# A change to a kernel

A Trainium2 kernel in Tile. Each change is traced through the code before it is run; then its result is given, and at the end why.

## The inputs

From the reference program:

~~~python
D_MODEL = 1024
BATCH = 1
SEQ = 512
DEPTH = 2
N_MIXERS = 4
N_META = 16
Q_BLOCK = 128
EPS = 1e-6
POOL_WINDOWS = (2, 4, 8, 16)
N_POOL_GROUPS = len(POOL_WINDOWS)
POOL_GROUP = D_MODEL // N_POOL_GROUPS
N_HEADS = 16
HEAD_DIM = D_MODEL // N_HEADS
MLA_HEADS = 16
MLA_Q_RANK = 384
MLA_KV_RANK = 256
MLA_NOPE = 64
MLA_ROPE = 32
MLA_V = 64
ROPE_THETA = 10000.0
D_FF = ((-(-8 * D_MODEL // 3) + 255) // 256) * 256
kernel_name = "hybrid_pool_sb_mla_fox_trunk"
_drawn_inputs = setup_inputs
def setup_inputs(seed: int = 0) -> dict:
    key = jax.random.key(seed)
    ks = jax.random.split(key, 24)
    f32 = jnp.float32
    def w(k, shape, fan_in):
        return jax.random.normal(k, shape, f32) * (fan_in ** -0.5)
    def gain(k, shape):
        return 1.0 + 0.02 * jax.random.normal(k, shape, f32)
    nA, nB, nC, nD = (_n_layers_of(m) for m in range(N_MIXERS))
    D = D_MODEL
    return {
        "x": jax.random.normal(ks[0], (BATCH, SEQ, D), f32),
        "meta": jax.random.normal(ks[1], (N_META, D), f32),
        "norm_mix": gain(ks[2], (DEPTH, D)),
        "norm_ffn": gain(ks[3], (DEPTH, D)),
        "pool_w": w(ks[4], (nA, N_POOL_GROUPS, POOL_GROUP, POOL_GROUP), POOL_GROUP),
        "pool_scale": gain(ks[5], (nA, D)),
        "sb_w_qkv": w(ks[6], (nB, D, 3 * N_HEADS * HEAD_DIM), D),
        "sb_w_o": w(ks[7], (nB, N_HEADS * HEAD_DIM, D), N_HEADS * HEAD_DIM),
        "mla_w_down": w(ks[8], (nC, D, MLA_Q_RANK + MLA_KV_RANK + MLA_ROPE), D),
        "mla_q_norm": gain(ks[9], (nC, MLA_Q_RANK)),
        "mla_kv_norm": gain(ks[10], (nC, MLA_KV_RANK)),
        "mla_w_uq": w(ks[11], (nC, MLA_Q_RANK, MLA_HEADS * (MLA_NOPE + MLA_ROPE)), MLA_Q_RANK),
        "mla_w_ukv": w(ks[12], (nC, MLA_KV_RANK, MLA_HEADS * (MLA_NOPE + MLA_V)), MLA_KV_RANK),
        "mla_w_o": w(ks[13], (nC, MLA_HEADS * MLA_V, D), MLA_HEADS * MLA_V),
        "fox_w_qkvf": w(ks[14], (nD, D, 3 * N_HEADS * HEAD_DIM + N_HEADS), D),
        "fox_b_f": 2.0 + 0.5 * jax.random.normal(ks[15], (nD, N_HEADS), f32),
        "fox_w_o": w(ks[16], (nD, N_HEADS * HEAD_DIM, D), N_HEADS * HEAD_DIM),
        "ffn_w_gate": w(ks[17], (DEPTH, D, D_FF), D),
        "ffn_w_up": w(ks[18], (DEPTH, D, D_FF), D),
        "ffn_w_down": w(ks[19], (DEPTH, D_FF, D), D_FF),
        "final_norm": gain(ks[20], (D,)),
    }
def setup_inputs(seed=0):
    import zlib
    import numpy as np
    out = dict(_drawn_inputs(seed))
    spreads = {}
    factors = {'norm_mix': 2.948, 'norm_ffn': 3.562, 'pool_scale': 3.461, 'final_norm': 2.946}
    for name, (base, spread) in spreads.items():
        noise = np.random.default_rng([zlib.crc32(name.encode()), seed]).standard_normal(out[name].shape)
        drawn = base * np.exp(spread * noise) if base else spread * noise
        out[name] = __import__('jax').numpy.asarray(drawn.astype(out[name].dtype))
    for name, factor in factors.items():
        out[name] = (out[name] * factor).astype(out[name].dtype)
    return out
~~~

## The kernel

This version passes the check below.

~~~python
from contextlib import ExitStack
import concourse.bass as bass
import concourse.tile as tile
from concourse import mybir
from concourse._compat import with_exitstack
F32 = mybir.dt.float32
F32R = mybir.dt.float32r
BF16 = mybir.dt.bfloat16
AF = mybir.ActivationFunctionType
ALU = mybir.AluOpType
P = 128
D = 1024
KC = D // P
SEQ = 512
META = 16
L = SEQ + META
HALF = L // 2
NH = 16
HD = 64
FF = 2816
NF = FF // P
EPS = 1e-6
WINDOWS = (2, 4, 8, 16)
BAND = 272
BOFF = 16
ROUNDS = ((0, 4), (4, 8), (8, 12), (12, 16), (16, 20), (20, 22))
NA = 1
BLK_OFF = (0, 144, 416, 832)
STRIP = 1360
LAST = (143, 415, 831, 1359)
def f32(ap):
    return ap.bitcast(F32)
@with_exitstack
def trunk(ctx: ExitStack, tc: tile.TileContext, x, meta, norm_mix, norm_ffn, pool_w, pool_scale, w_qkv, w_o,
          w_gate, w_up, w_down, final_norm, c_ident, c_band, c_mband, c_mask, out):
    nc = tc.nc
    const = ctx.enter_context(tc.tile_pool(name="const", bufs=1))
    main = ctx.enter_context(tc.tile_pool(name="main", bufs=1))
    small = ctx.enter_context(tc.tile_pool(name="small", bufs=2))
    psum = ctx.enter_context(tc.tile_pool(name="psum", bufs=1, space=bass.MemoryType.PSUM))
    turn = [0]
    NBLK = 29
    def blk(name, dt=F32, n=L):
        return main.tile([P, n], dt, tag="blk", name=name, bufs=NBLK)
    def ps(name, kind=None):
        if kind is None:
            kind = ("a" * NA + "b" * (4 - NA))[turn[0] % 4]
            turn[0] += 1
        return psum.tile([P, 2, 512], F32, tag="ps" + kind, name=name, bufs={"a": NA, "b": 4 - NA}[kind])
    def h2(t):
        return t.rearrange("p (a b) -> p a b", a=2)
    def wraw(src, name, eng=None):
        n, m = src.shape[1], src.shape[2]
        raw = main.tile([P, n * m], F32, tag="wraw", name=name, bufs=3)
        v = raw.rearrange("p (a b) -> p a b", a=n)
        (eng or nc.sync).dma_start(out=v, in_=src)
        return v
    def wsplit(v, name):
        n, m = v.shape[1], v.shape[2]
        hi = main.tile([P, n * m], F32R, tag="whi", name=name + "h", bufs=4)
        lo = main.tile([P, n * m], F32R, tag="wlo", name=name + "l", bufs=4)
        hv = hi.rearrange("p (a b) -> p a b", a=n)
        lv = lo.rearrange("p (a b) -> p a b", a=n)
        nc.scalar.copy(hv, v)
        nc.vector.tensor_tensor(out=lv, in0=v, in1=f32(hv), op=ALU.subtract)
        return hv, lv
    class Cols:
        def __init__(self, src, name, n=2):
            self.src, self.name, self.n, self.c = src, name, n, -1
        def unit(self, c):
            if c // self.n != self.c:
                self.c = c // self.n
                w = self.n * P
                self.raw = wraw(self.src[:, self.c * w:(self.c + 1) * w].rearrange("(k p) f -> p k f", p=P),
                                f"{self.name}r{self.c}")
            o = (c % self.n) * P
            return wsplit(self.raw[:, :, o:o + P], f"{self.name}{c}")
    def mm3(outs, wh, wl, xh, xl, start, stop, more=False):
        for i, (w, xx) in enumerate(((wh, xh), (wh, xl), (wl, xh))):
            for o, sl in outs:
                nc.tensor.matmul(o, lhsT=w, rhs=xx[:, sl], start=start and i == 0, stop=stop and i == 2,
                                 skip_group_check=more)
    AB = (slice(0, HALF), slice(HALF, L))
    TOK = slice(META, L)
    def ab(pt):
        return [(pt[:, 0, :HALF], AB[0]), (pt[:, 1, :HALF], AB[1])]
    ident = const.tile([P, P], F32, name="ident")
    identb = const.tile([P, P], BF16, name="identb")
    ones = const.tile([P, P], F32, name="ones")
    maskb = const.tile([P, 144], BF16, name="maskb")
    epst = const.tile([P, 1], F32, name="epst")
    gains = const.tile([P, 48], F32, name="gains")
    nc.vector.memset(ones, 1.0)
    nc.vector.memset(epst, EPS)
    hT = [blk(f"h{c}") for c in range(KC)]
    def rstd_of(ss, n, name, scale=1.0 / D):
        v = small.tile([P, 8], F32, tag="rsv", name=name + "v")[:, :n]
        r = small.tile([P, 8], F32, tag="rsr", name=name + "r")[:, :n]
        t = small.tile([P, 8], F32, tag="rst", name=name + "t")[:, :n]
        nc.vector.tensor_scalar(v, ss, scale, EPS, op0=ALU.mult, op1=ALU.add)
        nc.scalar.activation(t, v, AF.Sqrt)
        nc.vector.reciprocal(r, t)
        nc.vector.tensor_tensor(out=t, in0=r, in1=r, op=ALU.mult)
        nc.vector.tensor_tensor(out=t, in0=t, in1=v, op=ALU.mult)
        nc.vector.tensor_scalar(t, t, -0.5, 1.5, op0=ALU.mult, op1=ALU.add)
        nc.vector.tensor_tensor(out=r, in0=r, in1=t, op=ALU.mult)
        return r
    STARTS = (0, 128, 256, 384, 400)
    def norm_parts(gcol, name):
        uh, ul = [], []
        for c in range(KC):
            a, b = blk(f"{name}uh{c}", F32R), blk(f"{name}ul{c}", F32R)
            g = gains[:, gcol + c:gcol + c + 1]
            nc.scalar.activation(a, hT[c], AF.Copy, scale=g)
            nc.vector.scalar_tensor_tensor(b, hT[c], g, f32(a), op0=ALU.mult, op1=ALU.subtract)
            uh.append(a)
            ul.append(b)
        acc = blk(name + "acc")
        for c in range(KC):
            if c == 0:
                nc.scalar.activation(acc, hT[c], AF.Square)
            else:
                sq = blk(f"{name}sq{c}")
                nc.scalar.activation(sq, hT[c], AF.Square)
                nc.vector.tensor_tensor(out=acc, in0=acc, in1=sq, op=ALU.add)
        return uh, ul, acc
    def norm_bcast(acc, name, kind):
        pb = ps(name + "pb", kind)
        pss = pb[:, 1, 64:72]
        for j, s in enumerate(STARTS):
            nc.tensor.matmul(pss[:, j:j + 1], lhsT=acc[:, s:s + P], rhs=ones[:, 0:1], start=True, stop=True)
        ss = small.tile([P, 8], F32, tag="rss", name=name + "ss")[:, :5]
        nc.vector.tensor_copy(ss, pss[:, 0:5])
        r = rstd_of(ss, 5, name)
        for j, s in enumerate(STARTS):
            dg = small.tile([P, P], F32, tag="dg", name=name + "dg")
            nc.vector.tensor_scalar(dg, ident, r[:, j:j + 1], None, op0=ALU.mult)
            lo = s if j < 4 else 512
            n = P if j < 4 else META
            o = pb[:, 0, lo:lo + n] if j < 4 else pb[:, 1, 0:n]
            nc.tensor.matmul(o, lhsT=ones, rhs=dg[:, lo - s:lo - s + n], start=True, stop=True)
        rb = blk(name + "rb")
        nc.vector.tensor_copy(rb[:, 0:512], pb[:, 0, :])
        nc.vector.tensor_copy(rb[:, 512:L], pb[:, 1, 0:META])
        return rb
    with tc.tile_pool(name="start", bufs=1) as sp:
        nc.scalar.activation(sp.tile([P, 1], F32, name="warm"), epst, AF.Sqrt)
        xt = [sp.tile([P, D], F32, name=f"x{i}") for i in range(4)]
        mt = sp.tile([META, D], F32, name="mt")
        band_raw = sp.tile([P, 4 * BAND], F32, name="bandr")
        mband = sp.tile([META, 4, 32], F32, name="mband")
        grow = sp.tile([48, P], F32, name="grow")
        mask_raw = sp.tile([P, 144], F32, name="maskr")
        pwr = main.tile([P, 2, 4, 256], F32, tag="wraw", name="pwr", bufs=3)
        for i in range(4):
            nc.sync.dma_start(out=xt[i], in_=x[0, i * P:(i + 1) * P, :])
            if i == 0:
                nc.scalar.dma_start(out=mt, in_=meta)
                nc.scalar.dma_start(out=ident, in_=c_ident)
        nc.sync.dma_start(out=band_raw, in_=c_band)
        for i, (r0, src) in enumerate(((0, norm_mix), (16, norm_ffn), (32, pool_scale))):
            nc.scalar.dma_start(out=grow[r0:r0 + src.shape[0] * KC], in_=src.rearrange("l (c p) -> (l c) p", p=P))
        nc.scalar.dma_start(out=grow[40:48], in_=final_norm.rearrange("(c p) -> c p", p=P))
        nc.scalar.dma_start(out=mband, in_=c_mband)
        nc.scalar.dma_start(out=mask_raw, in_=c_mask)
        for k in range(2):
            nc.sync.dma_start(out=pwr[:, k], in_=pool_w[0, :, k * P:(k + 1) * P, :].rearrange("g p d -> p g d"))
        band = sp.tile([P, 4 * BAND], F32R, name="band")
        ahs, als = [], []
        def token_norm(t, n, name, on_act):
            ss = sp.tile([P, 1], F32, name=name + "s")
            sq = sp.tile([P, D], F32, name="sqj", bufs=2)
            if on_act:
                nc.scalar.activation(sq[:n], t, AF.Square, accum_out=ss[:n])
            else:
                nc.vector.scalar_tensor_tensor(sq[:n], t, 1.0, t, op0=ALU.mult, op1=ALU.mult, accum_out=ss[:n])
            v = sp.tile([P, 1], F32, name=name + "v")
            r = sp.tile([P, 1], F32, name=name + "r")
            q = sp.tile([P, 1], F32, name=name + "q")
            nc.vector.tensor_scalar(v[:n], ss[:n], 1.0 / D, EPS, op0=ALU.mult, op1=ALU.add)
            nc.scalar.activation(q[:n], v[:n], AF.Sqrt)
            nc.vector.reciprocal(r[:n], q[:n])
            nc.vector.tensor_scalar(q[:n], r[:n], r[:n], v[:n], op0=ALU.mult, op1=ALU.mult)
            nc.vector.tensor_scalar(q[:n], q[:n], -0.5, 1.5, op0=ALU.mult, op1=ALU.add)
            nc.vector.tensor_tensor(out=r[:n], in0=r[:n], in1=q[:n], op=ALU.mult)
            return r
        for i in range(4):
            r = token_norm(xt[i], P, f"tn{i}", i % 2 == 0)
            ah = sp.tile([P, D], F32R, name=f"ah{i}")
            al = sp.tile([P, D], F32R, name=f"al{i}")
            nc.scalar.activation(ah, xt[i], AF.Copy, scale=r)
            nc.vector.scalar_tensor_tensor(al, xt[i], r, f32(ah), op0=ALU.mult, op1=ALU.subtract)
            ahs.append(ah)
            als.append(al)
            if i == 0:
                r = token_norm(mt, META, "tnm", True)
                am = sp.tile([META, D], F32, name="am")
                nc.vector.tensor_scalar(am, mt, r[:META], None, op0=ALU.mult)
        nc.vector.tensor_copy(band, band_raw)
        pg = ps("pgain")
        nc.tensor.transpose(pg[:, 0, 0:48], grow, ident[0:48, 0:48])
        nc.vector.tensor_copy(gains, pg[:, 0, 0:48])
        ph, pl = [], []
        for c in range(KC):
            g = c // 2
            cs = slice(c * P, (c + 1) * P)
            pp = ps(f"pool{c}")
            def bsl(off, n):
                o = g * BAND + BOFF + off
                return band[:, o:o + n]
            def mm2(o, i, off, n, start, stop):
                nc.tensor.matmul(o, lhsT=ahs[i][:, cs], rhs=bsl(off, n), start=start, stop=False)
                nc.tensor.matmul(o, lhsT=als[i][:, cs], rhs=bsl(off, n), start=False, stop=stop)
            mm2(pp[:, 0, 0:HALF], 0, -META, HALF, True, False)
            nc.tensor.matmul(pp[:, 0, 0:32], lhsT=am[:, cs], rhs=mband[:, g, :], start=False, stop=False)
            mm2(pp[:, 0, 144:HALF], 1, 0, 120, False, True)
            mm2(pp[:, 1, 0:HALF], 2, HALF - 272, HALF, True, False)
            mm2(pp[:, 1, 0:24], 1, 120, 24, False, False)
            mm2(pp[:, 1, 136:HALF], 3, 0, 128, False, True)
            a, b = blk(f"ph{c}", F32R), blk(f"pl{c}", F32R)
            gc = gains[:, c:c + 1]
            nc.scalar.activation(h2(a), pp[:, :, :HALF], AF.Copy, scale=gc)
            nc.vector.scalar_tensor_tensor(h2(b), pp[:, :, :HALF], gc, f32(h2(a)), op0=ALU.mult, op1=ALU.subtract)
            ph.append(a)
            pl.append(b)
            if c < 2:
                if c == 0:
                    pws = []
                pws.append(wsplit(pwr[:, c], f"pw{c}"))
        nc.vector.tensor_copy(identb, ident)
        nc.vector.tensor_copy(maskb, mask_raw)
        for c in range(KC):
            g, d = c // 2, c % 2
            cs = slice(c * P, (c + 1) * P)
            pt = ps(f"xT{c}")
            nc.tensor.transpose(pt[:, 0, 0:META], mt[:, cs], ident[0:META, 0:META])
            for i in range(3):
                nc.tensor.transpose(pt[:, 0, META + i * P:META + (i + 1) * P], xt[i][:, cs], ident)
            nc.tensor.transpose(pt[:, 1, 0:P], xt[3][:, cs], ident)
            pm = ps(f"mix{c}")
            for k in range(2):
                ds = slice(d * P, (d + 1) * P)
                mm3(ab(pm), pws[k][0][:, g, ds], pws[k][1][:, g, ds], ph[2 * g + k], pl[2 * g + k], k == 0, k == 1)
            nc.scalar.copy(hT[c][:, 0:400], pt[:, 0, 0:400])
            nc.scalar.copy(hT[c][:, 400:L], pt[:, 1, 0:P])
            nc.vector.scalar_tensor_tensor(h2(hT[c]), pm[:, :, :HALF], gains[:, 32 + c:33 + c], h2(hT[c]),
                                           op0=ALU.mult, op1=ALU.add)
    def ffn(layer, gcol, after=None):
        full = layer == 0
        t0 = 0 if full else META
        n = (L - t0) // 2
        nt = 2 * n
        tok = slice(t0, L)
        halves = (slice(t0, t0 + n), slice(t0 + n, L))
        sh = (lambda t: t.rearrange("p (a b) -> p a b", a=2))
        rows = {"gate": w_gate[layer], "up": w_up[layer], "down": w_down[layer]}
        raws = {}
        def raw_gu(kind, f):
            if f % 2 == 0:
                raws[kind] = wraw(rows[kind][:, f * P:(f + 2) * P].rearrange("(k p) f -> p k f", p=P),
                                  f"r{kind}{layer}_{f}")
            return raws[kind][:, :, (f % 2) * P:(f % 2 + 1) * P]
        def down(r, c, hid):
            f0, f1 = ROUNDS[r]
            nf = f1 - f0
            if c % 4 == 0:
                raws["down"] = wraw(rows["down"][f0 * P:f1 * P, c * P:(c + 4) * P].rearrange("(k p) f -> p k f", p=P),
                                    f"rd{layer}_{r}_{c}")
            dh, dl = wsplit(raws["down"][:, :, (c % 4) * P:(c % 4 + 1) * P], f"wd{layer}_{r}_{c}")
            if full:
                pd = ps(f"pd{r}_{c}")
                o = [(pd[:, i, :n], slice(i * n, (i + 1) * n)) for i in range(2)]
                dv, hv = pd[:, :, :n], sh(hT[c])
            else:
                if c % 2 == 0:
                    raws["pd"] = ps(f"pd{r}_{c}")
                dv, hv = raws["pd"][:, c % 2, :], hT[c][:, tok]
                o = [(dv, slice(0, nt))]
            for j in range(nf):
                mm3(o, dh[:, j, :], dl[:, j, :], hid[j][0], hid[j][1], j == 0, j == nf - 1)
            nc.vector.tensor_tensor(out=hv, in0=dv, in1=hv, op=ALU.add)
        with tc.tile_pool(name=f"ffn{layer}", bufs=1) as fp:
            def wk(name):
                return fp.tile([P, HALF], F32, tag="wk", name=name, bufs=8)[:, :n]
            def split_hid(f, hd):
                hh, hl = blk(f"hh{f}", F32R)[:, :nt], blk(f"hl{f}", F32R)[:, :nt]
                nc.scalar.copy(hh, hd)
                nc.vector.tensor_tensor(out=hl, in0=hd, in1=f32(hh), op=ALU.subtract)
                return hh, hl
            def plain(f):
                parts = [wsplit(raw_gu(kind, f), f"w{kind}{f}") for kind in ("gate", "up")]
                if full:
                    pts = [ps(f"pg{f}", "b"), ps(f"pu{f}", "b")]
                    outs = [[(t[:, i, :n], halves[i]) for i in range(2)] for t in pts]
                    vals = [t[:, :, :n] for t in pts]
                    v = sh
                else:
                    t = ps(f"pgu{f}", "b")
                    outs = [[(t[:, i, :], tok)] for i in range(2)]
                    vals = [t[:, i, :] for i in range(2)]
                    v = lambda t: t
                for o, (wh, wl) in zip(outs, parts):
                    for k in range(KC):
                        mm3(o, wh[:, k, :], wl[:, k, :], uh[k], ul[k], k == 0, k == KC - 1)
                if f == 0:
                    fst.append(norm_bcast(acc, f"fb{layer}", "a"))
                rb = fst[0]
                g, sg, u = blk(f"g{f}")[:, :nt], blk(f"sg{f}")[:, :nt], blk(f"u{f}")[:, :nt]
                nc.vector.tensor_tensor(out=v(g), in0=vals[0], in1=v(rb[:, tok]), op=ALU.mult)
                nc.scalar.activation(sg, g, AF.Sigmoid)
                nc.vector.tensor_tensor(out=v(u), in0=vals[1], in1=v(rb[:, tok]), op=ALU.mult)
                nc.vector.tensor_tensor(out=g, in0=g, in1=sg, op=ALU.mult)
                nc.vector.tensor_tensor(out=u, in0=g, in1=u, op=ALU.mult)
                return split_hid(f, u)
            xh = [fp.tile([P, 4, HALF], F32R, name=f"xh{i}")[:, :, :n] for i in range(7)]
            xl = [fp.tile([P, 4, HALF], F32R, name=f"xl{i}")[:, :, :n] for i in range(7)]
            def operands():
                rb = fst[0]
                for m in range(4):
                    xn = []
                    for c in (m, m + 4):
                        t = blk(f"xn{c}")
                        nc.vector.scalar_tensor_tensor(t[:, tok], hT[c][:, tok], gains[:, gcol + c:gcol + c + 1],
                                                       rb[:, tok], op0=ALU.mult, op1=ALU.mult)
                        xn.append(t)
                    b11, b12, b21, b22 = [t[:, s] for t in xn for s in halves]
                    t1, t2, t3, t4 = [wk(f"t{i}") for i in range(4)]
                    for o, a, b in ((t1, b12, b11), (t2, b22, t1), (t3, b22, b12), (t4, b21, t2)):
                        nc.vector.tensor_tensor(out=o, in0=a, in1=b, op=ALU.subtract)
                    for i, o in enumerate((b11, t2, t1, b21, t3, b22, t4)):
                        nc.scalar.copy(xh[i][:, m, :], o)
                        nc.vector.tensor_tensor(out=xl[i][:, m, :], in0=o, in1=f32(xh[i][:, m, :]), op=ALU.subtract)
            def strassen(f):
                g, u = raw_gu("gate", f), raw_gu("up", f)
                a11, a12, a21, a22 = g[:, 0:4], g[:, 4:8], u[:, 0:4], u[:, 4:8]
                s21 = fp.tile([P, 8, P], F32, tag="sums", name="s21", bufs=3)
                s34 = fp.tile([P, 8, P], F32, tag="sums", name="s34", bufs=3)
                s2, s1, s3, s4 = s21[:, 0:4], s21[:, 4:8], s34[:, 0:4], s34[:, 4:8]
                for o, a, b, op in ((s1, a21, a22, ALU.add), (s2, s1, a11, ALU.subtract), (s3, a11, a21, ALU.subtract),
                                    (s4, a12, s2, ALU.subtract)):
                    nc.gpsimd.tensor_tensor(out=o, in0=a, in1=b, op=op)
                w = []
                for i, src in enumerate((g, s21, s34, a22)):
                    wh, wl = wsplit(src, f"ws{f}_{i}")
                    w += [(wh[:, j:j + 4], wl[:, j:j + 4]) for j in range(0, src.shape[1], 4)]
                wa11, wa12, ws2, ws1, ws3, ws4, wa22 = w
                pab, pc = ps(f"pab{f}"), ps(f"pc{f}")
                pa, pb, pc = pab[:, 0, :n], pab[:, 1, :n], pc[:, 0, :n]
                def prod(o, w, i, start):
                    for k in range(4):
                        mm3([(o, slice(0, n))], w[0][:, k, :], w[1][:, k, :], xh[i][:, k, :], xl[i][:, k, :],
                            start and k == 0, k == 3, not start)
                def keep(o, name):
                    t = wk(name)
                    nc.scalar.copy(t, o)
                    return t
                prod(pa, wa11, 0, True)
                m1 = keep(pa, "m1")
                prod(pb, ws2, 1, True)
                m6 = keep(pb, "m6")
                prod(pc, ws1, 2, True)
                m5 = keep(pc, "m5")
                prod(pa, wa12, 3, False)
                prod(pb, ws3, 4, False)
                m67 = keep(pb, "m67")
                prod(pc, ws4, 5, False)
                prod(pb, wa22, 6, False)
                g, sg, u = blk(f"g{f}")[:, :nt], blk(f"sg{f}")[:, :nt], blk(f"u{f}")[:, :nt]
                a, b = slice(0, n), slice(n, nt)
                tt = nc.vector.tensor_tensor
                nc.scalar.activation(sg[:, a], pa, AF.Sigmoid)
                tt(out=g[:, a], in0=pa, in1=sg[:, a], op=ALU.mult)
                tt(out=m6, in0=m6, in1=m1, op=ALU.add)
                tt(out=g[:, b], in0=pc, in1=m6, op=ALU.add)
                nc.scalar.activation(sg[:, b], g[:, b], AF.Sigmoid)
                tt(out=u[:, a], in0=pb, in1=m1, op=ALU.add)
                tt(out=m67, in0=m67, in1=m1, op=ALU.add)
                tt(out=u[:, b], in0=m67, in1=m5, op=ALU.add)
                tt(out=g[:, b], in0=g[:, b], in1=sg[:, b], op=ALU.mult)
                tt(out=u, in0=g, in1=u, op=ALU.mult)
                return split_hid(f, u)
            uh, ul, acc = norm_parts(gcol, f"f{layer}")
            fst = []
            prev = None
            for r, (f0, f1) in enumerate(ROUNDS):
                hid = []
                for f in range(f0, f1):
                    hid.append(plain(f) if f < 2 else strassen(f))
                    if f == 1:
                        operands()
                    if prev is not None:
                        per = KC // (f1 - f0)
                        for c in range((f - f0) * per, (f - f0 + 1) * per):
                            down(r - 1, c, prev)
                prev = hid
        done = after() if after is not None else lambda c: None
        for c in range(KC):
            down(len(ROUNDS) - 1, c, prev)
            done(c)
    ffn(0, 16)
    with tc.tile_pool(name="att", bufs=1) as ap:
        uh, ul, acc = norm_parts(8, "an")
        estrip = ap.tile([P, STRIP], BF16, name="estrip")
        nc.gpsimd.memset(estrip, 0.0)
        for c in LAST:
            nc.gpsimd.memset(estrip[:, c:c + 1], 1.0)
        cq, ck, cv = (Cols(w_qkv[0, :, i * D:(i + 1) * D], n, 1) for i, n in enumerate(("wq", "wk", "wv")))
        rbs = []
        def proj(p):
            res = []
            for i, cw in enumerate((cq, ck, cv)):
                wh, wl = cw.unit(p)
                pp = ps(f"pj{p}_{i}", "a")
                for k in range(KC):
                    mm3(ab(pp), wh[:, k, :], wl[:, k, :], uh[k], ul[k], k == 0, k == KC - 1)
                if not rbs:
                    rb = norm_bcast(acc, "ab", "b")
                    r8 = blk("r8")
                    nc.vector.tensor_scalar(r8, rb, HD ** -0.5, None, op0=ALU.mult)
                    rbs.extend((r8, rb, rb))
                f = blk(f"qf{p}_{i}")
                nc.vector.tensor_tensor(out=h2(f), in0=pp[:, :, :HALF], in1=h2(rbs[i]), op=ALU.mult)
                if i < 2:
                    a, b = (ap.tile([P, L], F32R, tag="qk", name=f"qk{p}_{i}{n}", bufs=6) for n in "hl")
                    nc.scalar.copy(a, f)
                    nc.vector.tensor_tensor(out=b, in0=f, in1=f32(a), op=ALU.subtract)
                    res.append((a, b))
                else:
                    pv = ps(f"pv{p}", "b")
                    for t in range(4):
                        nc.tensor.transpose(pv[:, 0, t * P:(t + 1) * P], f[:, META + t * P:META + (t + 1) * P], ident)
                    nc.tensor.transpose(pv[0:META, 1, 0:P], f[:, 0:META], ident)
                    vv = ap.tile([P, 5, 2, 2, HD], F32R, tag="vv", name=f"vv{p}", bufs=2)
                    for n, sl, src in ((P, slice(0, 4), pv[:, 0, :].rearrange("p (t h d) -> p t h d", t=4, h=2)),
                                       (META, slice(4, 5), pv[0:META, 1, 0:P].rearrange("p (t h d) -> p t h d", t=1, h=2))):
                        nc.scalar.copy(vv[:n, sl, :, 0, :], src)
                        nc.vector.tensor_tensor(out=vv[:n, sl, :, 1, :], in0=src, in1=f32(vv[:n, sl, :, 0, :]),
                                                op=ALU.subtract)
                    res.append(vv)
            return res
        def scores(p, hd, q, k):
            hs = slice(hd * HD, (hd + 1) * HD)
            sg = ap.tile([P, STRIP], F32, tag="sg", name=f"sg{p}{hd}", bufs=2)
            kp = ap.tile([P, STRIP], F32, tag="kp", name=f"kp{p}{hd}", bufs=2)
            t1, t2 = ps(f"z1{p}{hd}", "b"), ps(f"z2{p}{hd}", "b")
            regions = ([(0, t1[:, 0, 0:144], 0, 144), (1, t1[:, 0, 144:416], 0, 272), (2, t1[:, 1, 0:416], 0, 416)],
                       [(3, t2[:, 0, 0:HALF], 0, HALF), (3, t2[:, 1, 0:HALF], HALF, L)])
            diag = {0: t1[:, 0, 16:144], 1: t1[:, 0, 288:416], 2: t1[:, 1, 272:416], 3: t2[:, 1, 136:264]}
            for tz, regs in zip((t1, t2), regions):
                for i, o, k0, k1 in regs:
                    qs = slice(META + i * P, META + (i + 1) * P)
                    last = k1 >= META + (i + 1) * P
                    for j, (a, b) in enumerate(((0, 0), (0, 1), (1, 0))):
                        nc.tensor.matmul(o, lhsT=q[a][hs, qs], rhs=k[b][hs, k0:k1], start=j == 0,
                                         stop=j == 2 and not last)
                    if last:
                        dgo = diag[i]
                        nc.tensor.matmul(dgo, lhsT=identb, rhs=maskb[:, 0:dgo.shape[1]], start=False, stop=True)
                n = 416 if tz is t1 else HALF
                o = 0 if tz is t1 else 832
                src = tz[:, :, 0:n]
                for dst, s in ((kp, -1.0), (sg, 1.0)):
                    nc.scalar.activation(dst[:, o:o + 2 * n].rearrange("p (a b) -> p a b", a=2), src, AF.Sigmoid, scale=s)
            nc.vector.tensor_tensor_scan(kp[:, ::-1], kp[:, ::-1], estrip[:, ::-1], 1.0, op0=ALU.mult, op1=ALU.max)
            nc.vector.tensor_tensor(out=sg[:, 0:STRIP - 1], in0=sg[:, 0:STRIP - 1], in1=kp[:, 1:STRIP], op=ALU.mult)
            return sg
        def attend(p, hd, sg, vv, of):
            def tr(o, i, t, n=P):
                c0 = BLK_OFF[i] + (0 if t == 0 else META + (t - 1) * P)
                nc.tensor.transpose(o, sg[:, c0:c0 + n], ident)
            p1, p2 = ps(f"t1{p}{hd}", "b"), ps(f"t2{p}{hd}", "b")
            for i in range(4):
                tr(p1[:, 0, i * P:(i + 1) * P], i, 1)
            for i in range(1, 4):
                tr(p1[:, 1, (i - 1) * P:i * P], i, 2)
            tr(p1[:, 1, 384:512], 3, 4)
            for i in range(2, 4):
                tr(p2[:, 0, (i - 2) * P:(i - 1) * P], i, 3)
            for i in range(4):
                tr(p2[0:META, 1, i * P:(i + 1) * P], i, 0, META)
            a1 = [ap.tile([P, 2, 512], F32R, tag="a1", name=f"a1{p}{hd}{n}", bufs=3) for n in "hl"]
            a2 = [ap.tile([P, 256], F32R, tag="a2", name=f"a2{p}{hd}{n}", bufs=2) for n in "hl"]
            a0 = [ap.tile([META, 512], F32R, tag="a0", name=f"a0{p}{hd}{n}", bufs=2) for n in "hl"]
            for (a, b), src in ((a1, p1), (a2, p2[:, 0, 0:256]), (a0, p2[0:META, 1, :])):
                nc.scalar.copy(a, src)
                nc.vector.tensor_tensor(out=b, in0=src, in1=f32(a), op=ALU.subtract)
            po = ps(f"po{p}{hd}", "b")
            parts = ((0, [x_[:, 0, :] for x_ in a1], 0), (1, [x_[:, 1, 0:384] for x_ in a1], 1),
                     (2, a2, 2), (3, [x_[:, 1, 384:512] for x_ in a1], 3))
            lw = vv[0:META, 4, hd].rearrange("p a d -> p (a d)")
            for j in range(2):
                nc.tensor.matmul(po[:, 0, :], lhsT=lw, rhs=a0[j], start=j == 0, stop=False)
            for t, aa, i0 in parts:
                lw = vv[:, t, hd].rearrange("p a d -> p (a d)")
                for j in range(2):
                    nc.tensor.matmul(po[:, 0, i0 * P:512], lhsT=lw, rhs=aa[j], start=False, stop=t == 3 and j == 1)
            sh = ap.tile([HD, SEQ], F32, tag="sh", name=f"sh{p}{hd}", bufs=1)
            nc.scalar.copy(sh, po[HD:P, 0, :])
            nc.vector.tensor_tensor(out=of[hd * HD:(hd + 1) * HD], in0=po[0:HD, 0, :], in1=sh, op=ALU.add)
        osp = {}
        def finish(p, of):
            a, b = (ap.tile([P, SEQ], F32R, tag="os", name=f"os{p}{n}", bufs=10) for n in "hl")
            nc.scalar.copy(a, of)
            nc.vector.tensor_tensor(out=b, in0=of, in1=f32(a), op=ALU.subtract)
            osp[p] = (a, b)
        def wo(p0, p1):
            n = p1 - p0
            cw = Cols(w_o[0][p0 * P:p1 * P, :], f"wo{p0}")
            for c in range(KC):
                wh, wl = cw.unit(c)
                if c % 2 == 0:
                    pw = ps(f"pw{p0}_{c}", "a")
                for j in range(n):
                    mm3([(pw[:, c % 2, :], slice(0, SEQ))], wh[:, j, :], wl[:, j, :], *osp[p0 + j], j == 0, j == n - 1)
                nc.vector.tensor_tensor(out=hT[c][:, TOK], in0=pw[:, c % 2, :], in1=hT[c][:, TOK], op=ALU.add)
        cur = proj(0)
        for p in range(NH // 2):
            (q, k, vv) = cur
            of = ap.tile([P, SEQ], F32, tag="of", name=f"of{p}", bufs=1)
            s0 = scores(p, 0, q, k)
            s1 = scores(p, 1, q, k)
            attend(p, 0, s0, vv, of)
            attend(p, 1, s1, vv, of)
            finish(p, of)
            if p + 1 < NH // 2:
                cur = proj(p + 1)
            if p == 2:
                wo(0, 3)
        wo(3, 6)
        wo(6, 8)
    box = {}
    def final():
        fin = ctx.enter_context(tc.tile_pool(name="fin", bufs=1))
        ot = box["ot"] = fin.tile([P, 4, D], F32, name="ot")
        def chunk(c):
            hv = hT[c][:, TOK]
            hg = blk(f"hg{c}")[:, :SEQ]
            sq = blk(f"fsq{c}")[:, :SEQ]
            nc.scalar.activation(hg, hv, AF.Copy, scale=gains[:, 40 + c:41 + c])
            nc.scalar.activation(sq, hv, AF.Square)
            if c:
                nc.vector.tensor_tensor(out=box["acc"], in0=box["acc"], in1=sq, op=ALU.add)
            else:
                box["acc"] = sq
            pt = ps(f"fo{c}")
            for i in range(4):
                nc.tensor.transpose(pt[:, 0, i * P:(i + 1) * P], hg[:, i * P:(i + 1) * P], ident)
            nc.scalar.copy(ot[:, :, c * P:(c + 1) * P], pt[:, 0, :].rearrange("p (t d) -> p t d", t=4))
        return chunk
    ffn(1, 24, final)
    ot, acc = box["ot"], box["acc"]
    pss = ps("fss")
    for i in range(4):
        nc.tensor.matmul(pss[:, 0, i:i + 1], lhsT=acc[:, i * P:(i + 1) * P], rhs=ones[:, 0:1], start=True, stop=True)
    r = rstd_of(pss[:, 0, 0:4], 4, "fin")
    for i in range(4):
        if i % 2 == 0:
            nc.vector.tensor_scalar(ot[:, i, :], ot[:, i, :], r[:, i:i + 1], None, op0=ALU.mult)
        else:
            nc.scalar.activation(ot[:, i, :], ot[:, i, :], AF.Copy, scale=r[:, i:i + 1])
        (nc.sync if i % 2 == 0 else nc.scalar).dma_start(out=out[0, i * P:(i + 1) * P, :], in_=ot[:, i, :])
def _consts(np):
    ident = np.eye(P, dtype=np.float32)
    p = np.arange(P)[:, None]
    band = np.zeros((P, len(WINDOWS), BAND), np.float32)
    d = np.arange(BAND)[None, :] - BOFF - p
    mband = np.zeros((META, len(WINDOWS), 32), np.float32)
    t = np.arange(32)[None, :]
    s = np.arange(META)[:, None]
    for g, w in enumerate(WINDOWS):
        band[:, g] = ((d >= 0) & (d < w)) * np.float32(1.0 / w) - (d == 0)
        cnt = np.minimum(t + 1, w).astype(np.float32)
        mband[:, g] = ((t >= s) & (t - s < w)) / cnt - (t == s)
    mask = np.where(np.arange(144)[None, :] >= p, np.float32(-1e30), np.float32(0.0))
    return {"c_ident": ident, "c_band": band.reshape(P, -1), "c_mband": mband, "c_mask": mask}
_INS = ["x", "meta", "norm_mix", "norm_ffn", "pool_w", "pool_scale", "sb_w_qkv", "sb_w_o", "ffn_w_gate", "ffn_w_up",
        "ffn_w_down", "final_norm"]
def kernel(**inputs):
    import numpy as np
    import concourse.bacc as bacc
    from concourse.bass_utils import run_bass_kernel_spmd
    nc = bacc.Bacc("TRN2", target_bir_lowering=False, num_devices=1)
    arrays, args = {}, []
    for name, a in [(n, inputs[n]) for n in _INS] + list(_consts(np).items()):
        a = np.ascontiguousarray(a)
        arrays[f"in_{name}_dram"] = a
        args.append(nc.dram_tensor(f"in_{name}_dram", a.shape, mybir.dt.from_np(a.dtype), kind="ExternalInput").ap())
    args.append(nc.dram_tensor("out_0_dram", (1, SEQ, D), F32, kind="ExternalOutput").ap())
    with tile.TileContext(nc) as tc:
        trunk(tc, *args)
    r = run_bass_kernel_spmd(nc, [arrays], core_ids=[0])
    return r.results[0]["out_0_dram"]
~~~

## The check

Each version is built for the chip and then run in the instruction-level simulator with its race detector on. The run must end, and the outputs must be finite and agree with the reference within bounds. A version can fail by a data race, a semaphore race, a deadlock, NaN or inf, wrong values, a read of memory that it has not written, or a refusal by the build. The simulator fills memory that was never written with NaN and refuses most reads of bytes that still belong to an earlier tile. Tile gives a tile its slot at its first write; tiles of one tag take their slots in the order in which the code first writes them, while other ready work may be reordered; a deadlock over slots is found when the kernel is built.

## Change 1, to the kernel above

~~~diff
--- before.py
+++ after.py
@@ -21,10 +21,12 @@
 NF = FF // P
 EPS = 1e-6
 WINDOWS = (2, 4, 8, 16)
-BAND = 272
-BOFF = 16
+BAND = 528
+BOFF = 144
 ROUNDS = ((0, 4), (4, 8), (8, 12), (12, 16), (16, 20), (20, 22))
 NA = 1
+RUSH = 600
+PLAIN = 4
 BLK_OFF = (0, 144, 416, 832)
 STRIP = 1360
 LAST = (143, 415, 831, 1359)
@@ -147,7 +149,9 @@
         nc.scalar.activation(sp.tile([P, 1], F32, name="warm"), epst, AF.Sqrt)
         xt = [sp.tile([P, D], F32, name=f"x{i}") for i in range(4)]
         mt = sp.tile([META, D], F32, name="mt")
-        band_raw = sp.tile([P, 4 * BAND], F32, name="bandr")
+        band_raw = sp.tile([P, 4, 144], F32, name="bandr")
+        zero = sp.tile([P, 4, 144], F32, name="zero")
+        nc.gpsimd.memset(zero, 0.0)
         mband = sp.tile([META, 4, 32], F32, name="mband")
         grow = sp.tile([48, P], F32, name="grow")
         mask_raw = sp.tile([P, 144], F32, name="maskr")
@@ -165,27 +169,22 @@
         nc.scalar.dma_start(out=mask_raw, in_=c_mask)
         for k in range(2):
             nc.sync.dma_start(out=pwr[:, k], in_=pool_w[0, :, k * P:(k + 1) * P, :].rearrange("g p d -> p g d"))
-        band = sp.tile([P, 4 * BAND], F32R, name="band")
+        band = sp.tile([P, 4, BAND], F32R, name="band")
         ahs, als = [], []
-        def token_norm(t, n, name, on_act):
-            ss = sp.tile([P, 1], F32, name=name + "s")
+        ss = sp.tile([P, 5], F32, name="ss")
+        nc.vector.memset(ss, 1.0)
+        for i, t in enumerate((xt[0], mt, xt[1], xt[2], xt[3])):
+            n = t.shape[0]
+            j = (0, 4, 1, 2, 3)[i]
             sq = sp.tile([P, D], F32, name="sqj", bufs=2)
-            if on_act:
-                nc.scalar.activation(sq[:n], t, AF.Square, accum_out=ss[:n])
+            if i in (0, 1, 3):
+                nc.scalar.activation(sq[:n], t, AF.Square, accum_out=ss[:n, j:j + 1])
             else:
-                nc.vector.scalar_tensor_tensor(sq[:n], t, 1.0, t, op0=ALU.mult, op1=ALU.mult, accum_out=ss[:n])
-            v = sp.tile([P, 1], F32, name=name + "v")
-            r = sp.tile([P, 1], F32, name=name + "r")
-            q = sp.tile([P, 1], F32, name=name + "q")
-            nc.vector.tensor_scalar(v[:n], ss[:n], 1.0 / D, EPS, op0=ALU.mult, op1=ALU.add)
-            nc.scalar.activation(q[:n], v[:n], AF.Sqrt)
-            nc.vector.reciprocal(r[:n], q[:n])
-            nc.vector.tensor_scalar(q[:n], r[:n], r[:n], v[:n], op0=ALU.mult, op1=ALU.mult)
-            nc.vector.tensor_scalar(q[:n], q[:n], -0.5, 1.5, op0=ALU.mult, op1=ALU.add)
-            nc.vector.tensor_tensor(out=r[:n], in0=r[:n], in1=q[:n], op=ALU.mult)
-            return r
+                nc.vector.scalar_tensor_tensor(sq[:n], t, 1.0, t, op0=ALU.mult, op1=ALU.mult,
+                                               accum_out=ss[:n, j:j + 1])
+        rx = rstd_of(ss, 5, "rx")
         for i in range(4):
-            r = token_norm(xt[i], P, f"tn{i}", i % 2 == 0)
+            r = rx[:, i:i + 1]
             ah = sp.tile([P, D], F32R, name=f"ah{i}")
             al = sp.tile([P, D], F32R, name=f"al{i}")
             nc.scalar.activation(ah, xt[i], AF.Copy, scale=r)
@@ -193,10 +192,12 @@
             ahs.append(ah)
             als.append(al)
             if i == 0:
-                r = token_norm(mt, META, "tnm", True)
                 am = sp.tile([META, D], F32, name="am")
-                nc.vector.tensor_scalar(am, mt, r[:META], None, op0=ALU.mult)
-        nc.vector.tensor_copy(band, band_raw)
+                nc.vector.tensor_scalar(am, mt, rx[:META, 4:5], None, op0=ALU.mult)
+        nc.vector.tensor_copy(band[:, :, 0:BOFF], zero)
+        nc.vector.tensor_copy(band[:, :, BOFF:BOFF + 144], band_raw)
+        nc.vector.tensor_copy(band[:, :, BOFF + 144:BOFF + 288], zero)
+        nc.vector.tensor_copy(band[:, :, BOFF + 288:], zero[:, :, 0:BAND - BOFF - 288])
         pg = ps("pgain")
         nc.tensor.transpose(pg[:, 0, 0:48], grow, ident[0:48, 0:48])
         nc.vector.tensor_copy(gains, pg[:, 0, 0:48])
@@ -206,17 +207,16 @@
             cs = slice(c * P, (c + 1) * P)
             pp = ps(f"pool{c}")
             def bsl(off, n):
-                o = g * BAND + BOFF + off
-                return band[:, o:o + n]
+                return band[:, g, BOFF + off:BOFF + off + n]
             def mm2(o, i, off, n, start, stop):
                 nc.tensor.matmul(o, lhsT=ahs[i][:, cs], rhs=bsl(off, n), start=start, stop=False)
                 nc.tensor.matmul(o, lhsT=als[i][:, cs], rhs=bsl(off, n), start=False, stop=stop)
             mm2(pp[:, 0, 0:HALF], 0, -META, HALF, True, False)
             nc.tensor.matmul(pp[:, 0, 0:32], lhsT=am[:, cs], rhs=mband[:, g, :], start=False, stop=False)
-            mm2(pp[:, 0, 144:HALF], 1, 0, 120, False, True)
+            mm2(pp[:, 0, 0:HALF], 1, -144, HALF, False, True)
             mm2(pp[:, 1, 0:HALF], 2, HALF - 272, HALF, True, False)
-            mm2(pp[:, 1, 0:24], 1, 120, 24, False, False)
-            mm2(pp[:, 1, 136:HALF], 3, 0, 128, False, True)
+            mm2(pp[:, 1, 0:HALF], 1, 120, HALF, False, False)
+            mm2(pp[:, 1, 0:HALF], 3, -136, HALF, False, True)
             a, b = blk(f"ph{c}", F32R), blk(f"pl{c}", F32R)
             gc = gains[:, c:c + 1]
             nc.scalar.activation(h2(a), pp[:, :, :HALF], AF.Copy, scale=gc)
@@ -282,6 +282,8 @@
         with tc.tile_pool(name=f"ffn{layer}", bufs=1) as fp:
             def wk(name):
                 return fp.tile([P, HALF], F32, tag="wk", name=name, bufs=8)[:, :n]
+            def gw(name):
+                return fp.tile([P, L], F32, tag="gw", name=name, bufs=4)[:, :nt]
             def split_hid(f, hd):
                 hh, hl = blk(f"hh{f}", F32R)[:, :nt], blk(f"hl{f}", F32R)[:, :nt]
                 nc.scalar.copy(hh, hd)
@@ -305,7 +307,7 @@
                 if f == 0:
                     fst.append(norm_bcast(acc, f"fb{layer}", "a"))
                 rb = fst[0]
-                g, sg, u = blk(f"g{f}")[:, :nt], blk(f"sg{f}")[:, :nt], blk(f"u{f}")[:, :nt]
+                g, sg, u = (gw(f"{i}{f}") for i in ("g", "sg", "u"))
                 nc.vector.tensor_tensor(out=v(g), in0=vals[0], in1=v(rb[:, tok]), op=ALU.mult)
                 nc.scalar.activation(sg, g, AF.Sigmoid)
                 nc.vector.tensor_tensor(out=v(u), in0=vals[1], in1=v(rb[:, tok]), op=ALU.mult)
@@ -319,22 +321,22 @@
                 for m in range(4):
                     xn = []
                     for c in (m, m + 4):
-                        t = blk(f"xn{c}")
+                        t = fp.tile([P, L], F32, tag="xn", name=f"xn{c}", bufs=2)
                         nc.vector.scalar_tensor_tensor(t[:, tok], hT[c][:, tok], gains[:, gcol + c:gcol + c + 1],
                                                        rb[:, tok], op0=ALU.mult, op1=ALU.mult)
                         xn.append(t)
                     b11, b12, b21, b22 = [t[:, s] for t in xn for s in halves]
                     t1, t2, t3, t4 = [wk(f"t{i}") for i in range(4)]
                     for o, a, b in ((t1, b12, b11), (t2, b22, t1), (t3, b22, b12), (t4, b21, t2)):
-                        nc.vector.tensor_tensor(out=o, in0=a, in1=b, op=ALU.subtract)
+                        nc.gpsimd.tensor_tensor(out=o, in0=a, in1=b, op=ALU.subtract)
                     for i, o in enumerate((b11, t2, t1, b21, t3, b22, t4)):
                         nc.scalar.copy(xh[i][:, m, :], o)
                         nc.vector.tensor_tensor(out=xl[i][:, m, :], in0=o, in1=f32(xh[i][:, m, :]), op=ALU.subtract)
             def strassen(f):
                 g, u = raw_gu("gate", f), raw_gu("up", f)
                 a11, a12, a21, a22 = g[:, 0:4], g[:, 4:8], u[:, 0:4], u[:, 4:8]
-                s21 = fp.tile([P, 8, P], F32, tag="sums", name="s21", bufs=3)
-                s34 = fp.tile([P, 8, P], F32, tag="sums", name="s34", bufs=3)
+                s21 = fp.tile([P, 8, P], F32, tag="sums", name="s21", bufs=2)
+                s34 = fp.tile([P, 8, P], F32, tag="sums", name="s34", bufs=2)
                 s2, s1, s3, s4 = s21[:, 0:4], s21[:, 4:8], s34[:, 0:4], s34[:, 4:8]
                 for o, a, b, op in ((s1, a21, a22, ALU.add), (s2, s1, a11, ALU.subtract), (s3, a11, a21, ALU.subtract),
                                     (s4, a12, s2, ALU.subtract)):
@@ -365,7 +367,7 @@
                 m67 = keep(pb, "m67")
                 prod(pc, ws4, 5, False)
                 prod(pb, wa22, 6, False)
-                g, sg, u = blk(f"g{f}")[:, :nt], blk(f"sg{f}")[:, :nt], blk(f"u{f}")[:, :nt]
+                g, sg, u = (gw(f"{i}{f}") for i in ("g", "sg", "u"))
                 a, b = slice(0, n), slice(n, nt)
                 tt = nc.vector.tensor_tensor
                 nc.scalar.activation(sg[:, a], pa, AF.Sigmoid)
@@ -385,7 +387,7 @@
             for r, (f0, f1) in enumerate(ROUNDS):
                 hid = []
                 for f in range(f0, f1):
-                    hid.append(plain(f) if f < 2 else strassen(f))
+                    hid.append(plain(f) if f < PLAIN else strassen(f))
                     if f == 1:
                         operands()
                     if prev is not None:
@@ -418,25 +420,26 @@
                     r8 = blk("r8")
                     nc.vector.tensor_scalar(r8, rb, HD ** -0.5, None, op0=ALU.mult)
                     rbs.extend((r8, rb, rb))
-                f = blk(f"qf{p}_{i}")
-                nc.vector.tensor_tensor(out=h2(f), in0=pp[:, :, :HALF], in1=h2(rbs[i]), op=ALU.mult)
-                if i < 2:
-                    a, b = (ap.tile([P, L], F32R, tag="qk", name=f"qk{p}_{i}{n}", bufs=6) for n in "hl")
-                    nc.scalar.copy(a, f)
-                    nc.vector.tensor_tensor(out=b, in0=f, in1=f32(a), op=ALU.subtract)
-                    res.append((a, b))
-                else:
-                    pv = ps(f"pv{p}", "b")
-                    for t in range(4):
-                        nc.tensor.transpose(pv[:, 0, t * P:(t + 1) * P], f[:, META + t * P:META + (t + 1) * P], ident)
-                    nc.tensor.transpose(pv[0:META, 1, 0:P], f[:, 0:META], ident)
-                    vv = ap.tile([P, 5, 2, 2, HD], F32R, tag="vv", name=f"vv{p}", bufs=2)
-                    for n, sl, src in ((P, slice(0, 4), pv[:, 0, :].rearrange("p (t h d) -> p t h d", t=4, h=2)),
-                                       (META, slice(4, 5), pv[0:META, 1, 0:P].rearrange("p (t h d) -> p t h d", t=1, h=2))):
-                        nc.scalar.copy(vv[:n, sl, :, 0, :], src)
-                        nc.vector.tensor_tensor(out=vv[:n, sl, :, 1, :], in0=src, in1=f32(vv[:n, sl, :, 0, :]),
-                                                op=ALU.subtract)
-                    res.append(vv)
+                with tc.high_priority(offset=RUSH):
+                    f = blk(f"qf{p}_{i}")
+                    nc.vector.tensor_tensor(out=h2(f), in0=pp[:, :, :HALF], in1=h2(rbs[i]), op=ALU.mult)
+                    if i < 2:
+                        a, b = (ap.tile([P, L], F32R, tag="qk", name=f"qk{p}_{i}{n}", bufs=6) for n in "hl")
+                        nc.scalar.copy(a, f)
+                        nc.vector.tensor_tensor(out=b, in0=f, in1=f32(a), op=ALU.subtract)
+                        res.append((a, b))
+                    else:
+                        pv = ps(f"pv{p}", "b")
+                        for t in range(4):
+                            nc.tensor.transpose(pv[:, 0, t * P:(t + 1) * P], f[:, META + t * P:META + (t + 1) * P], ident)
+                        nc.tensor.transpose(pv[0:META, 1, 0:P], f[:, 0:META], ident)
+                        vv = ap.tile([P, 5, 2, 2, HD], F32R, tag="vv", name=f"vv{p}", bufs=2)
+                        for n, sl, src in ((P, slice(0, 4), pv[:, 0, :].rearrange("p (t h d) -> p t h d", t=4, h=2)),
+                                           (META, slice(4, 5), pv[0:META, 1, 0:P].rearrange("p (t h d) -> p t h d", t=1, h=2))):
+                            nc.scalar.copy(vv[:n, sl, :, 0, :], src)
+                            nc.vector.tensor_tensor(out=vv[:n, sl, :, 1, :], in0=src, in1=f32(vv[:n, sl, :, 0, :]),
+                                                    op=ALU.subtract)
+                        res.append(vv)
             return res
         def scores(p, hd, q, k):
             hs = slice(hd * HD, (hd + 1) * HD)
@@ -562,8 +565,8 @@
 def _consts(np):
     ident = np.eye(P, dtype=np.float32)
     p = np.arange(P)[:, None]
-    band = np.zeros((P, len(WINDOWS), BAND), np.float32)
-    d = np.arange(BAND)[None, :] - BOFF - p
+    band = np.zeros((P, len(WINDOWS), 144), np.float32)
+    d = np.arange(144)[None, :] - p
     mband = np.zeros((META, len(WINDOWS), 32), np.float32)
     t = np.arange(32)[None, :]
     s = np.arange(META)[:, None]
@@ -572,7 +575,7 @@
         cnt = np.minimum(t + 1, w).astype(np.float32)
         mband[:, g] = ((t >= s) & (t - s < w)) / cnt - (t == s)
     mask = np.where(np.arange(144)[None, :] >= p, np.float32(-1e30), np.float32(0.0))
-    return {"c_ident": ident, "c_band": band.reshape(P, -1), "c_mband": mband, "c_mask": mask}
+    return {"c_ident": ident, "c_band": band, "c_mband": mband, "c_mask": mask}
 _INS = ["x", "meta", "norm_mix", "norm_ffn", "pool_w", "pool_scale", "sb_w_qkv", "sb_w_o", "ffn_w_gate", "ffn_w_up",
         "ffn_w_down", "final_norm"]
 def kernel(**inputs):
~~~

### Trace

1. Inventory, in diff order.
   - Constants: `BAND` 528, `BOFF` 144, new `RUSH`, `PLAIN`.
   - Start pool: `band_raw` becomes [P,4,144]; new `zero` with a GpSimd memset; `band` becomes [P,4,528].
   - `token_norm` is replaced by one `ss` [P,5] and `rstd_of(ss, 5, "rx")`; `am` reads `rx[:META, 4:5]`.
   - Four `tensor_copy` calls fill `band`.
   - The pooling matmuls all become 264 columns wide.
   - FFN: new tag "gw" (4 slots) for `g, sg, u`; new tag "xn" (2 slots); operand sums move to GpSimd; "sums" drops from 3 slots to 2; units 2 and 3 become `plain`.
   - Attention: the evacuation in `proj` is put under `tc.high_priority`.
   - `_consts`: the band is 144 columns, passed as 3-D.

2. Is every column of `band` written? The copies cover 0:144, 144:288, 288:432, and 432:528 from `zero[:, :, 0:96]` (528-144-288 = 96). There is no gap. The windows read are offset -16 → 128..392, -144 → 0..264, -8 → 136..400, 120 → 264..528, -136 → 8..272. The largest end is exactly 528. `zero` is memset before its readers in the code, and Tile orders the pair. The DMA shapes agree: [128,4,144] on both sides.

3. Are the band values right? Host column x holds d = x - p, and it lands at 144 + x, so reading at offset `off` and column j gives d = off + j - p. The widest window needs d ≤ 15 with p ≤ 127, which is column 142, inside 144. Token tile i starts at position 16 + 128i. First half: i=0 needs -16 and i=1 needs -144. Second half starts at 264: i=1 needs 264-144 = 120, i=2 needs -8, i=3 needs -136. All five match the code. The extra columns multiply finite data by zero.

4. Accumulation flags. Half 0: `start=True` over 0:264, then adds, then i=1 with stop. Half 1: i=2 starts over 0:264, i=1 adds, i=3 stops. Each half is its own bank (512 fp32), so neither start clears the other's bits; the Trainium skill's PSUM page confines the clear to one bank. Every add lands on columns the starting matmul set.

5. Statistics. The order is x0→0, mt→4, x1→1, x2→2, x3→3. Does `rstd_of` read unwritten rows of column 4, partitions 16..127? `nc.vector.memset(ss, 1.0)` fills them, and 1/1024+EPS stays finite. Could `accum_out` add onto the 1.0? In the old code `ss` was never initialised, so adding would have given NaN; it overwrites. `t.shape[0]` on a tile is as usable as `v.shape[1]`, which `wsplit` already takes on tile `s21`. `rx` sits in tag "rsr" with two slots: ffn 0 takes the other, and attention's turn needs one of the two tiles dead, which `rx` is after the start block.

6. Space. Shared: const 1792, small 1280, main 61248+24576+32768 = 118592; sum 121664. FFN after: wk 8448, xh/xl 59136, sums 8192, gw 8448, xn 4224 = 88448; total 210112 bytes. The limit is about 208 KiB, about 212,800, so about 2,700 remain. As a cross-check, the attention pool is 90400, giving 212064, and it already builds at that size unchanged. `fin` opens after the FFN pool has closed. Start pool is about 80200 and fits easily.

7. "blk" with four plain units: does 29 suffice? Live while `uh`/`ul` are needed: hT 8 + 16 = 24, and `rb` makes 25 once `acc` is done. `hh0,hl0` make 27, `hh1,hl1` make 29. Now `hh2` finds no slot, and `uh`/`ul` are read by unit 3, later in the code. Is this a cycle? What does the last plain matmul of unit 3 need?
   - PSUM: `pg3,pu3` in tag "b", 3 slots. `pg2,pu2` are freed by the writes of g2 and u2, which go to "gw", not "blk".
   - "gw": u1 is released by hh1/hl1, which have slots 28 and 29. So g2, sg2, u2 are all obtainable.
   - Weights: `f % 2 == 1` reuses the raw tiles of unit 2. "whi"/"wlo" slots are freed by unit 2's and earlier matmuls.

   None of these waits on hh2. The copy into hh2 is merely not ready, while unit 3's splits on ScalarE and VectorE and its matmuls are ready, and ready work may pass it. After unit 3's matmuls 16 slots return, and hh2, hl2, hh3, hl3 follow. Under the old allocation g2 itself would have come from "blk", and PSUM would have stayed held; moving it to "gw" is what opens this chain. `operands` likewise no longer asks "blk" for anything.

8. "gw" later. With u2 stuck, g3, sg3, u3 take the other three once g2 and sg2 die at u2's product, which needs nothing blocked. Middle unit f=9: slots order sg, g, u; u9 waits only on u8's predecessors. `hh` needs hT 8 + two older rounds 16 + 2 = 26, below 29, and beyond that only on `down` calls earlier in the code. Last unit f=21 is the same. Layer 1 has the same counts with nt = 512.

9. "xn" and "wk": each trip m takes two xn and four wk of 8; all readers are in the trip. Reads are `t[:, s]` inside `tok`, exactly the bytes written. GpSimd operands are SBUF only. t2 reads t1 partition by partition, and Tile supplies the waits.

10. "sums" at 2: s21 and s34 of unit f are released by their `wsplit` reads. Those need "whi"/"wlo" slots from earlier products, never unit f+1's sums. This costs overlap only.

11. Do units 2 and 3 mean the same thing as `plain`? Gate and up of block f are multiplied by gain-scaled hT and then by `rb`; Strassen used already normalised `xn`. The result is equal. The first Strassen unit is f=4, even, so `raw_gu` loads fresh pairs, and `operands` ran after f=1. Removing two Strassen units drops four `ps` turns, so the a/b rotation keeps its phase.

12. `tc.high_priority(offset=RUSH)`: its body is not shown. Can early work starve a tag? First writes within a tag keep code order, so `pv{p+1}` cannot seize a "b" slot before `po` of pair p. "qk" holds 6: pair p's 4 plus q of p+1; k of p+1 waits for `scores(p)`, earlier in the code. No wait points forward.

13. Weighing: no certain fault appears. The riskiest point is hh2 in a full "blk", closed by `g, sg, u = (gw(...))` letting unit 3's matmuls run; next are the about 2,700 spare bytes and the unseen priority call. The forecast is a pass, with a slot deadlock as the main alternative.

Verdict before the run: it passes the check (chance of passing: 80 in 100).

### Result

The version passed the check.

## Why change 1 passed

A near version deadlocked:

~~~text
DeadlockException: Deadlock detected!
Tile hl1_823 (needed by I-825, InstTensorTensor from kernel.py::288) is waiting for a slot of tag 'blk' of pool 'main' (bufs=29); all of that tag's slots are held by f0uh0_495, f0uh1_499, f0uh2_503, f0uh3_507, f0uh4_511, f0uh5_515, f0uh6_519, f0uh7_523, f0ul0_496, f0ul1_500, f0ul2_504, f0ul3_508, f0ul4_512, f0ul5_516, f0ul6_520, f0ul7_524, fb0rb_693, h0_75, h1_76, h2_77, h3_78, h4_79, h5_80, h6_81, h7_82, hh0_704, hh1_822, hl0_705, u1_816.
Tile rgate0_6_1562 (needed by I-1563, InstDMACopy from kernel.py::58) is waiting for a slot of tag 'wraw' of pool 'main' (bufs=3); all of that tag's slots are held by rd0_0_0_1307, rgate0_4_1170, rup0_4_1172.
[cut]
~~~

From that version to this one (the hunks that bear on the fault; 2 others are left out):

~~~diff
--- before.py
+++ after.py
@@ -283,4 +283,6 @@
             def wk(name):
                 return fp.tile([P, HALF], F32, tag="wk", name=name, bufs=8)[:, :n]
+            def gw(name):
+                return fp.tile([P, L], F32, tag="gw", name=name, bufs=4)[:, :nt]
             def split_hid(f, hd):
                 hh, hl = blk(f"hh{f}", F32R)[:, :nt], blk(f"hl{f}", F32R)[:, :nt]
@@ -306,5 +308,5 @@
                     fst.append(norm_bcast(acc, f"fb{layer}", "a"))
                 rb = fst[0]
-                g, sg, u = blk(f"g{f}")[:, :nt], blk(f"sg{f}")[:, :nt], blk(f"u{f}")[:, :nt]
+                g, sg, u = (gw(f"{i}{f}") for i in ("g", "sg", "u"))
                 nc.vector.tensor_tensor(out=v(g), in0=vals[0], in1=v(rb[:, tok]), op=ALU.mult)
                 nc.scalar.activation(sg, g, AF.Sigmoid)
@@ -320,5 +322,5 @@
                     xn = []
                     for c in (m, m + 4):
-                        t = blk(f"xn{c}")
+                        t = fp.tile([P, L], F32, tag="xn", name=f"xn{c}", bufs=2)
                         nc.vector.scalar_tensor_tensor(t[:, tok], hT[c][:, tok], gains[:, gcol + c:gcol + c + 1],
                                                        rb[:, tok], op0=ALU.mult, op1=ALU.mult)
~~~

The tightest place is tag `blk`, 29 slots, while `PLAIN = 4` keeps `uh` and `ul` alive until unit 3's matmuls. Eight `hT`, sixteen `uh`/`ul` and `rb` take 25. `hh0, hl0, hh1, hl1` take the last four.

`g, sg, u = (gw(...))` in `plain` keeps scratch out of that count. `hh2` must wait, but `g2`, `sg2` and `u2` do not. The writes of `g2` and `u2` empty unit 2's PSUM tiles, unit 3's matmuls run, and sixteen slots return. `xn` in its own tag asks nothing of `blk` either.

The near version shows the opposite. Its 29 holders are those 25, `hh0`, `hl0`, `hh1` and `u1`. `hl1_823` waits for a slot, yet `u1` is an input of the subtraction that writes `hl1`, so it cannot leave first. The other exit, unit 3's matmuls, is likely shut because `g2` stands behind `hl1` in the tag and unit 2's PSUM stays full. The `wraw` wait likely follows from this.

The kernel before the change also used `blk` for `g`, `sg` and `u`. There `f < 2` ended the reads of `uh`/`ul` at unit 1, before `hl1` was needed. The deciding rule, a slot at first write in code order within a tag, is the stated rule of Tile; the message confirms the holders.

The trace in hindsight. The forecast was right. Step 7 decided it: 8 + 16 + 1 + 4 = 29, and unit 3's matmuls can finish without `hh2`. It names `g2` as the tile that the old allocation would have stopped; the near run stops one unit sooner, at `hl1` with `u1` held, by the same shortage. One line of step 1 is false: not all pooling matmuls become 264 columns wide, since the `mband` matmul still writes `pp[:, 0, 0:32]`; nothing later rests on it. Recounted: 210112 for the first FFN and 212064 for attention, under about 212,800; band windows end at 528; four `ps` turns dropped. Step 12 rested on the unseen body of `tc.high_priority`. The pass settles that doubt and the space sum, for build and simulator only; a chip was not run. The overwrite by `accum_out` rests on the earlier kernel, which passed with `ss` never initialised; adding onto the 1.0 would shift a sum of 1024 squares only slightly, so this pass alone need not expose it.

To carry over. When a change keeps tiles of a shared tag alive for more loop units, recount that tag at each first write up to their new last reader. Check also that the scratch which empties PSUM on the way to that reader does not queue in the same tag.
